# A change to a kernel

A Trainium2 kernel in Tile. Each change is traced through the code before it is run; then its result is given, and at the end why.

## The inputs

From the reference program:

~~~python
D_MODEL = 1024
BATCH = 1
SEQ = 512
DEPTH = 2
N_HEADS = 8
N_KV_HEADS = 2
HEAD_DIM = 64
ATTN_WIDTH = N_HEADS * HEAD_DIM
KV_WIDTH = N_KV_HEADS * HEAD_DIM
WINDOW = 128
BLOCK = 128
ROPE_DIM = HEAD_DIM // 4
ROPE_THETA = 500000.0
CONV_WIDTH = D_MODEL - ATTN_WIDTH
CONV_K = 3
MIX_WIDTH = ATTN_WIDTH + CONV_WIDTH
IN_WIDTH = ATTN_WIDTH + 2 * KV_WIDTH + 3 * CONV_WIDTH
SPLITS = (ATTN_WIDTH, ATTN_WIDTH + KV_WIDTH, ATTN_WIDTH + 2 * KV_WIDTH,
          ATTN_WIDTH + 2 * KV_WIDTH + CONV_WIDTH, ATTN_WIDTH + 2 * KV_WIDTH + 2 * CONV_WIDTH)
N_EXPERT_GROUPS = 4
EXPERTS_PER_GROUP = 8
N_EXPERTS = N_EXPERT_GROUPS * EXPERTS_PER_GROUP
TOP_K = 2
D_EXPERT = 512
MOE_BLOCK = 256
EPS = 1e-6
NEG_INF = -1e30
kernel_name = "hymba_style_hybrid_encoder"
_drawn_inputs = setup_inputs
def setup_inputs(seed: int = 0) -> dict:
    key = jax.random.key(seed)
    ks = jax.random.split(key, 17)
    f32 = jnp.float32
    nrm = lambda k, shape, scale: jax.random.normal(k, shape, f32) * scale
    res_scale = (2.0 * DEPTH) ** -0.5
    return {
        "x": nrm(ks[0], (BATCH, SEQ, D_MODEL), 1.0),
        "norm_mix": 1.0 + nrm(ks[1], (DEPTH, D_MODEL), 0.02),
        "w_in": nrm(ks[2], (DEPTH, D_MODEL, IN_WIDTH), D_MODEL ** -0.5),
        "attn_sink": nrm(ks[3], (DEPTH, N_HEADS), 0.5),
        "conv_w": nrm(ks[4], (DEPTH, CONV_K, CONV_WIDTH), CONV_K ** -0.5),
        "norm_attn_out": 1.0 + nrm(ks[5], (DEPTH, ATTN_WIDTH), 0.02),
        "norm_conv_out": 1.0 + nrm(ks[6], (DEPTH, CONV_WIDTH), 0.02),
        "w_out": nrm(ks[7], (DEPTH, MIX_WIDTH, D_MODEL), MIX_WIDTH ** -0.5 * res_scale),
        "norm_ffn": 1.0 + nrm(ks[8], (DEPTH, D_MODEL), 0.02),
        "w_router_group": nrm(ks[9], (DEPTH, D_MODEL, N_EXPERT_GROUPS), D_MODEL ** -0.5),
        "b_router_group": nrm(ks[10], (DEPTH, N_EXPERT_GROUPS), 0.01),
        "w_router_expert": nrm(ks[11], (DEPTH, D_MODEL, N_EXPERTS), D_MODEL ** -0.5),
        "b_router_expert": nrm(ks[12], (DEPTH, N_EXPERTS), 0.01),
        "w_expert_gate": nrm(ks[13], (DEPTH, N_EXPERTS, D_MODEL, D_EXPERT), D_MODEL ** -0.5),
        "w_expert_up": nrm(ks[14], (DEPTH, N_EXPERTS, D_MODEL, D_EXPERT), D_MODEL ** -0.5),
        "w_expert_down": nrm(ks[15], (DEPTH, N_EXPERTS, D_EXPERT, D_MODEL), D_EXPERT ** -0.5 * res_scale),
        "norm_final": 1.0 + nrm(ks[16], (D_MODEL,), 0.02),
    }
def setup_inputs(seed=0):
    import zlib
    import numpy as np
    out = dict(_drawn_inputs(seed))
    spreads = {}
    factors = {'attn_sink': 8.0,
     'norm_attn_out': 3.4,
     'norm_conv_out': 3.776,
     'norm_ffn': 2.805,
     'b_router_group': 5.68,
     'b_router_expert': 5.755,
     'norm_final': 2.864}
    for name, (base, spread) in spreads.items():
        noise = np.random.default_rng([zlib.crc32(name.encode()), seed]).standard_normal(out[name].shape)
        drawn = base * np.exp(spread * noise) if base else spread * noise
        out[name] = __import__('jax').numpy.asarray(drawn.astype(out[name].dtype))
    for name, factor in factors.items():
        out[name] = (out[name] * factor).astype(out[name].dtype)
    return out
~~~

## The kernel

This version passes the check below. Parts that the changes do not touch are left out, as marked.

~~~python
from contextlib import ExitStack
import numpy as np
import concourse.bass as bass
import concourse.tile as tile
from concourse import mybir
from concourse._compat import with_exitstack
F32 = mybir.dt.float32
F32R = mybir.dt.float32r
BF16 = mybir.dt.bfloat16
I32 = mybir.dt.int32
AF = mybir.ActivationFunctionType
OP = mybir.AluOpType
AX = mybir.AxisListType
P = 128
D = 1024
S = 512
NT = S // P
ND = D // P
DEPTH = 2
H = 8
HD = 64
E = 32
G = 4
EG = 8
DE = 512
NEG = -1e30
EPS = 1e-6
ROPE = 16
HALF = 8
FAR = 65536.0
PAIRS = [r + HALF if r < HALF else r - HALF if r < ROPE else r for r in range(32)]
STATIC = 4
BLOCKS = [
# ... lines 34 to 48 left out
NBLK = len(BLOCKS)
RANK, BASE, SLOTS, OFF, FIRST = [], [], [], [], []
for _b, _blk in enumerate(BLOCKS):
# ... lines 52 to 59 left out
    assert _o == P
assert sorted(RANK) == list(range(E)) and min(SLOTS) == 32 and RANK[:STATIC] == list(range(STATIC))
GROUPS = [(0, 1), (2,), (3, 4), (5, 6), (7, 8), (9, 10), (11, 12), (13,)]
GROUP_OF = {b: j for j, g in enumerate(GROUPS) for b in g}
WHOLE = 3
SUMS = {3: [0], 4: [1, 2], 5: [3, 4]}
MAXB = 32
NROW = 3 + 2 * E
def tiles_of(off, n):
    out = []
    while n:
        w = 128 if n >= 128 else 64 if n >= 64 else 32
        out.append((off, w))
        off, n = off + w, n - w
    return out
# ... lines 75 to 80 left out
C_N = _n
M_N = 2 * S + 3 * P
def shape_constants():
    c = np.zeros((P, C_N), np.float32)
    def put(name, v):
        a, b = _cols[name]
        c[:len(v), a:b] = v
# ... lines 88 to 101 left out
        sel[3 + n * E:3 + n * E + E, 2:] = np.eye(E)
    put("sel", sel)
    put("first", np.eye(E)[:1].T * np.ones((1, E)))
    put("rev", ones * (G - np.arange(G))[None, :])
    a, _ = _cols["rank"]
    c[:E, a] = RANK
    c[:E, a + 1] = force
    c[:E, a + 2] = SLOTS
    m = np.zeros((P, M_N), np.float32)
    pos = np.arange(S, dtype=np.float32)
    inv = np.float32(500000.0) ** (-np.arange(0, ROPE, 2, dtype=np.float32) / np.float32(ROPE))
    ang = pos[:, None] * inv[None, :].astype(np.float32)
    cos, sin = np.cos(ang).astype(np.float32), np.sin(ang).astype(np.float32)
    m[:, :S] = 1.0
    for b in (0, HD):
        for d in range(HALF):
            for r, sign in ((b + d, -1.0), (b + d + HALF, 1.0)):
                m[r, :S] = cos[:, d]
                m[r, S:2 * S] = sign * sin[:, d]
    qi, kj = np.arange(P)[:, None], np.arange(3 * P)[None, :]
    m[:, 2 * S:2 * S + 3 * P] = np.where(np.abs(kj - P - qi) <= P, 0.0, NEG)
    return np.concatenate([c, m], axis=1)
OSPLIT = [(kh, n, kk) for kh in (1, 0) for n in range(2) for kk in range(2)]
STEP = "P P K P S s T0 e T1 t1 n P R t0 w P P V v P P"
LATE = 1
PIN_MOE = NBLK
PINNED = "TG"
HEAD = ("T00 T01 T02 T03 T10 H00 T11 H01 T12 w0 H02 T13 H03 P00 T20 T30 H10 T21 T31 H11 T22 T32 H12 T23 T33 H13 w1 "
        "P01 c0 c1 c2 c3 P10 P11")
HEAD1 = ("f0 f1 f2 w0 T00 T10 H00 T01 T11 H01 f3 T02 T12 H02 T03 T13 H03 w1 P00 T20 T30 H10 T21 T31 H11 P10 "
         "T22 T32 H12 T23 T33 H13 c0 c1 c2 c3 P01 P11")
TURNS = ["BBCCDFBB", "BBBBCCBB"]
AHEAD = [2, 3]
BANKS = [["DF", "AA", "CC", "DF"], ["DF", "AA", "BB", "CC"]]
R_ATT, R_CNV, R_W, R_F, R_L = 0, 4, 8, 20, 28
N4 = 42
N2 = 6
KEEP_MIX, KEEP_OUT, KEEP_ROUTE, KEEP_FIRST, KEEP_SECOND, KEEP_PARTS, KEEP_LATE, KEEP_MOE = 28, 27, 5, 6, 8, 18, 20, 15
class Engine:
    def __init__(self, tc, engine):
        self.tc, self.engine, self.pinned = tc, engine, False
    def __getattr__(self, name):
        fn = getattr(self.engine, name)
        return (lambda *args, **kw: self.tc.keep_in_program_order(fn(*args, **kw))) if self.pinned else fn
@with_exitstack
def trunk(ctx, tc, x_d, norm_mix, w_in, attn_sink, conv_w, norm_attn_out, norm_conv_out, w_out,
          norm_ffn, w_rg, b_rg, w_re, b_re, w_gate, w_up, w_down, norm_final, consts, out, overflow=True):
    nc = tc.nc
    V, A, T, GP = (Engine(tc, e) for e in (nc.vector, nc.scalar, nc.tensor, nc.gpsimd))
    ctx.enter_context(tc.manual_schedule(engines={mybir.EngineType.SP}))
    fix = ctx.enter_context(tc.tile_pool(name="fix", bufs=1))
    t4p = ctx.enter_context(tc.tile_pool(name="t4", bufs=N4))
    t2p = ctx.enter_context(tc.tile_pool(name="t2", bufs=N2))
    smp = ctx.enter_context(tc.tile_pool(name="sm", bufs=1))
    psp = ctx.enter_context(tc.tile_pool(name="ps", bufs=2, space=bass.MemoryType.PSUM))
    def t4(shape, dt=F32):
        return t4p.tile(list(shape), dt, name="t4", tag="t4")
    def t2(shape, dt=F32):
        return t2p.tile(list(shape), dt, name="t2", tag="t2")
    def ps(tag, shape=(P, 512)):
        return psp.tile(list(shape), F32, name=tag, tag=tag, bufs=1 if tag in "DF" else 2)
    def small(name, shape, dt=F32, bufs=1):
        return smp.tile(list(shape), dt, name=name, tag=name, bufs=bufs)
    def f(ap):
        return ap.bitcast(F32)
    todo = []
    live = {}
    mem = {"held": 0, "keep": KEEP_MIX, "routed": -1, "experts": False}
    expert_of = {}
    def rows(w, n):
        return w.rearrange("(k p) c -> p k c", p=P)
    def load(key, shape, src, gate=-1):
        todo.append((key, shape, src, gate))
    FT = [("k", 4), ("v", 5), (("q", 0), 0)]
# ... lines 176 to 180 left out
        for n, (_, c) in enumerate(FT):
# ... lines 182 to 202 left out
    def expert(l, o):
        if (l, o) not in expert_of:
            expert_of[l, o] = nc.values_load(
                perm[l][o:o + 1, 0:1], engines=[mybir.EngineType.SP], min_val=0, max_val=E - 1,
                skip_runtime_bounds_check_because="a permutation of the experts' numbers")
        return expert_of[l, o]
    perm = {}
    def room(key):
        return max(mem["keep"], KEEP_MIX) if key[0] in ("in", "rope", "mask", "out") and mem["experts"] else mem["keep"]
    def pump(most=10 ** 6):
        while most and todo and mem["held"] < N4 - room(todo[-1][0]) and todo[-1][3] <= mem["routed"]:
            key, shape, src, _ = todo.pop()
            if isinstance(src, tuple):
                w, l, o, k0, k1 = src
                if o < STATIC:
                    src = w[l, o][k0:k1]
                else:
                    src = w[l][bass.ds(expert(l, o), 1), k0:k1, :].rearrange("o p f -> (o p) f")
                if len(shape) == 3:
                    src = src.rearrange("(p i) c -> p i c", i=2)
            t = t4(shape)
            nc.sync.dma_start(t[:, S:S + 3 * P] if key[0] == "mask" else t, src)
            live[key] = t
            mem["held"] += 1
            most -= 1
    def keep(n):
        mem["keep"] = n
        pump()
    def done(key):
        del live[key]
        mem["held"] -= 1
        pump()
    x = fix.tile([P, NT, D], F32, name="x")
    cst = fix.tile([P, C_N], F32, name="cst")
    nmix = DEPTH * ND
    npar = nmix + DEPTH * R_L
    par = t2([npar, P])
    sink = fix.tile([P, DEPTH, H], F32, name="sink")
    rb = fix.tile([P, DEPTH, G + E], F32, name="rb")
    wr = fix.tile([P, DEPTH, ND, G + E], F32, name="wr")
    def load_x(t):
        nc.sync.dma_start(x[:, t], x_d[0, t * P:(t + 1) * P, :])
    load_x(0)
    nc.sync.dma_start(cst[:, :P], consts[:, :P])
    nc.sync.dma_start(par[:nmix, :], norm_mix.rearrange("l (r p) -> (l r) p", p=P))
    load_x(1)
    pump(1)
    for t in range(2, NT):
        load_x(t)
    pump(5)
    nc.sync.dma_start(cst[:, P:], consts[:, P:C_N])
    gf = fix.tile([P, DEPTH, ND], F32, name="gf")
    for l in range(DEPTH):
        nc.sync.dma_start(gf[:, l].rearrange("p (c i) -> p c i", i=2), norm_ffn[l].rearrange("(c p i) -> p c i", p=P, i=2))
        b = nmix + l * R_L
        for src, o, n in ((norm_attn_out, R_ATT, 4), (norm_conv_out, R_CNV, 4), (norm_ffn, R_F, ND)):
            nc.sync.dma_start(par[b + o:b + o + n, :], src[l].rearrange("(r p) -> r p", p=P))
        nc.sync.dma_start(par[b + R_W:b + R_W + 12, :], conv_w[l].rearrange("t (r p) -> (t r) p", p=P))
    nc.sync.dma_start(sink, attn_sink[None].broadcast_to([P, DEPTH, H]))
    pump(6)
    nc.sync.dma_start(rb[:, :, :G], b_rg[None].broadcast_to([P, DEPTH, G]))
    nc.sync.dma_start(rb[:, :, G:], b_re[None].broadcast_to([P, DEPTH, E]))
    for l in range(DEPTH):
        nc.sync.dma_start(wr[:, l, :, :G], w_rg[l].rearrange("(k p) e -> p k e", p=P))
        nc.sync.dma_start(wr[:, l, :, G:], w_re[l].rearrange("(k p) e -> p k e", p=P))
    pump()
    def C(name):
        a, b = _cols[name]
        return cst[:, a:b]
    ident, iota = C("id"), C("iota")
    gx = fix.tile([P, DEPTH, ND], F32, name="gx")
    onesf = fix.tile([P, 1], F32, name="onesf")
    V.memset(onesf, 1.0 / 512)
    mhalf = fix.tile([P, 4], F32, name="mhalf")
    V.memset(mhalf, -0.5)
    onesb = fix.tile([P, P], BF16, name="onesb")
    V.memset(onesb, 1.0)
    manyb = fix.tile([P, E], BF16, name="manyb")
    V.memset(manyb, float(E))
    trib = fix.tile([P, P], BF16, name="trib")
    prm = fix.tile([P, npar], F32, name="prm")
    tr = fix.tile([P, NT, 2], F32, name="tr")
    def pin(*engines):
        for e in (V, A, T, GP):
            e.pinned = e in engines
    def late_parameters():
        was = [e for e in (V, A, T, GP) if e.pinned]
        pin(V, T)
        V.tensor_copy(trib, C("tri"))
        V.tensor_copy(tr[:, :, 0], C("tok"))
        pp = ps("F", (P, P))
        T.transpose(pp[:, :npar], par, ident[:npar, :npar])
        V.tensor_copy(prm, pp[:, :npar])
        pin(*was)
    def mixer_norms():
        pp = ps("F", (P, P))
        T.transpose(pp[:, :nmix], par[:nmix], ident[:nmix, :nmix])
        V.tensor_copy(gx.rearrange("p l k -> p (l k)"), pp[:, :nmix])
    def router_weights():
        for l in range(DEPTH):
            was = [e for e in (V, A, T, GP) if e.pinned]
            pin(V, *was)
            V.tensor_tensor(wr[:, l], wr[:, l], prm[:, nmix + l * R_L + R_F:nmix + l * R_L + R_F + ND, None].to_broadcast([P, ND, G + E]),
                            op=OP.mult)
            pin(*was)
    def transpose4(dst, srcs):
        for n, s in enumerate(srcs):
            T.transpose(dst[:, n * P:(n + 1) * P], s, ident)
    def rstd_of(mean, o, engine=GP):
        engine.tensor_scalar(o, mean, EPS, None, op0=OP.add)
        GP.tensor_tensor(o, o, mhalf[:, :o.shape[1]], op=OP.pow)
        return o
    def row_rstd(t, o=None):
        ss = small("ss", [P, 1], bufs=4)
        junk = t2([P, D], BF16)
        A.activation(junk, x[:, t], AF.Square, scale=D ** -0.5, accum_out=ss)
        return rstd_of(ss, small("rstd", [P, 1], bufs=8) if o is None else o)
    def halves_rstd(p):
        ss = small("ssh", [P, 2], bufs=4)
        for n in range(2):
            A.activation(t2([P, 512], BF16), p[n], AF.Square, scale=D ** -0.5, accum_out=ss[:, n:n + 1])
        o = small("rstd", [P, 1], bufs=8)
        GP.tensor_scalar(o, ss[:, 0:1], ss[:, 1:2], EPS, op0=OP.add, op1=OP.add)
        GP.tensor_tensor(o, o, mhalf[:, 0:1], op=OP.pow)
        return o
    def split(src, scale, hi, lo, engine=V):
        if scale is None:
            A.activation(hi, src, AF.Copy)
            engine.tensor_sub(lo, src, f(hi))
        else:
            A.activation(hi, src, AF.Copy, scale=scale)
            V.scalar_tensor_tensor(lo, src, scale, f(hi), op0=OP.mult, op1=OP.subtract)
    def chunk(t, k):
        c = k // 2
        return x[:, t, c * 256:(c + 1) * 256].rearrange("p (q i) -> p i q", i=2)[:, k % 2]
    wsp = {}
    def wsplit(l, n):
        hi, lo = t4([P, ND, P], F32R), t4([P, ND, P], F32R)
        split(live["in", l, n], None, hi, lo, GP if n < 2 and n + l else V)
        wsp[n] = (hi, lo)
        done(("in", l, n))
    def mixer(l, before):
        b0 = nmix + l * R_L
        g_att, g_cnv = prm[:, b0 + R_ATT:b0 + R_ATT + 4], prm[:, b0 + R_CNV:b0 + R_CNV + 4]
        cw = prm[:, b0 + R_W:b0 + R_W + 12].rearrange("p (t c) -> p t c", t=3)
        hhi, hlo = ([t4([P, 2, S], F32R) for _ in range(ND // 2)] for _ in range(2))
        pin(V, A, T)
        def proj(n, p, k0, k1, s=slice(0, S)):
            hi, lo = wsp[n]
            for k in range(k0, k1):
                a, b = hhi[k // 2][:, k % 2, s], hlo[k // 2][:, k % 2, s]
                T.matmul(p[:, s], hi[:, k], a, start=k == 0, stop=False)
                T.matmul(p[:, s], hi[:, k], b, start=False, stop=False)
                T.matmul(p[:, s], lo[:, k], a, start=False, stop=k == ND - 1)
        pp, hp = {}, {}
        rsv = small("rsv", [P, 3, NT])
        tags = list(TURNS[l])
        def stage(what, a, b):
            if what == "f":
                p = before(a)
                if p:
                    A.activation(x[:, a, :512], p[0], AF.Copy)
                    V.tensor_copy(x[:, a, 512:], p[1])
            elif what == "T":
                key = a // 2, b
                if key not in hp:
                    hp[key] = ps(tags.pop(0), (P, 2, 2 * P))
                for i in range(2):
                    T.transpose(hp[key][:, i, a % 2 * P:(a % 2 + 1) * P], x[:, a, (2 * b + i) * P:(2 * b + i + 1) * P], ident)
            elif what == "H":
                p, s = hp.pop((a, b)), slice(a * 2 * P, (a + 1) * 2 * P)
                for i in range(2):
                    split(p[:, i], gx[:, l, 2 * b + i:2 * b + i + 1], hhi[b][:, i, s], hlo[b][:, i, s])
            elif what == "w":
                wsplit(l, a)
            elif what == "P":
                if a not in pp:
                    pp[a] = ps("A")
                proj(a, pp[a], 0, ND, slice(b * 256, b * 256 + 256))
            else:
                A.activation(t2([P, D], BF16), x[:, a], AF.Square, scale=D ** -0.5, accum_out=rsv[:, 0, a:a + 1])
                if a == NT - 1:
                    rstd_of(rsv[:, 0], rsv[:, 1])
                    GP.tensor_mul(rsv[:, 2], rsv[:, 1], rsv[:, 1])
        if l == 0:
            mixer_norms()
        for what in (HEAD, HEAD1)[l].split():
            stage(what[0], int(what[1]), int((what + "0")[2]))
        pin()
        rope, mask = live["rope", l], live["mask", l][:, S:S + 3 * P]
        sq_row = live["mask", l][:, :S]
        cos, sin = rope[:, 0], rope[:, 1]
        st, q = {}, {}
        k2, kl = (t4([P, 2, S], F32R) for _ in range(2))
        v2 = t4([P, NT, 2, 2, HD], F32R)
        yc = [t4([P, 2, S]) for _ in range(2)]
        ya = [t4([P, 2, S]) for _ in range(2)]
        SM, PT, Y = {}, {}, {}
        def half(n):
            return slice(n * HD, (n + 1) * HD)
        pend = []
        def flush():
            while pend:
                pend.pop(0)()
        def normed():
            w = ps("C")
            for t in range(NT):
                T.matmul(w[:, t * P:(t + 1) * P], rsv[:, 1, t:t + 1].to_broadcast([P, P]), ident, start=t == 0,
                         stop=t == NT - 1, skip_group_check=True)
            V.tensor_mul(cos, cos, w)
            V.tensor_mul(sin, sin, w)
            A.activation(sq_row, w, AF.Square)
        pend.append(normed)
        def roped(p, scale, use):
            a, b = t2([P, S]), t2([P, S])
            A.activation(a, p, AF.Copy, scale=scale)
            def rest():
                V.stream_shuffle(b, a, PAIRS)
                GP.tensor_mul(a, a, cos)
                V.tensor_mul(b, b, sin)
                V.tensor_add(a, a, b)
                use(a)
            pend.append(rest)
        def take_k(a):
            for g in range(2):
                r, o = half(g), half(1 - g)
                A.activation(k2[r, g], a[r], AF.Copy)
                V.tensor_sub(kl[r, g], a[r], f(k2[r, g]))
                GP.tensor_copy(k2[o, g], f(k2[r, g]))
                GP.tensor_copy(kl[o, g], f(kl[r, g]))
        def take_q(j, a):
            q[j] = t4([P, 2, S], F32R)
            for hf in range(2):
                r, o = half(hf), half(1 - hf)
                A.activation(q[j][r, hf], a[r], AF.Copy)
                V.tensor_sub(q[j][o, hf], a[r], f(q[j][r, hf]))
        def take_v(a):
            w = ps("A")
            transpose4(w, [a[:, t * P:(t + 1) * P] for t in range(NT)])
            w = w.rearrange("p (t g c) -> p t g c", t=NT, g=2)
            for t in range(NT):
                split(w[:, t], rsv[:, 1, t:t + 1], v2[:, t, :, 0], v2[:, t, :, 1])
        def take(what, p):
            if what == "k":
                roped(p, 1.0, take_k)
            elif what == "v":
                a = t2([P, S])
                A.activation(a, p, AF.Copy)
                pend.append(lambda: take_v(a))
            elif what[0] == "q":
                roped(p, HD ** -0.5, lambda a: take_q(what[1], a))
            elif what[0] == "u":
                st["u"] = t2([P, S])
                V.tensor_mul(st["u"], p, sq_row)
            elif what[0] == "c":
                cu = t4([P, S + 2])
                GP.memset(cu[:, 0:1], 0.0)
                GP.memset(cu[:, S + 1:S + 2], 0.0)
                c, v = what[1], st["u"]
                V.tensor_mul(cu[:, 1:S + 1], p, v)
                A.activation(v, cu[:, 1:S + 1], AF.Copy, scale=cw[:, 1, c:c + 1])
                V.scalar_tensor_tensor(v, cu[:, 0:S], cw[:, 0, c:c + 1], v, op0=OP.mult, op1=OP.add)
                V.scalar_tensor_tensor(v, cu[:, 2:S + 2], cw[:, 2, c:c + 1], v, op0=OP.mult, op1=OP.add)
            else:
                c = what[1]
                V.tensor_mul(yc[c // 2][:, c % 2], p, st["u"])
                sums("c", c, yc[c // 2][:, c % 2])
        ssp = ps("F", (P, 2, NT))
        sqs = t4([P, 2, S])
        def sums(kind, c, y):
            n = 0 if kind == "c" else 1
            if c == 0:
                A.activation(sqs[:, n], y, AF.Square)
                return
            sq = t2([P, S])
            A.activation(sq, y, AF.Square)
            GP.tensor_add(sqs[:, n], sqs[:, n], sq)
            if c < 3:
                return
            def rest():
                for t in range(NT):
                    T.matmul(ssp[:, n, t:t + 1], sqs[:, n, t * P:(t + 1) * P], onesf, start=n == 0 and t == 0,
                             stop=True, skip_group_check=True)
            pend.append(rest)
        def half_rstd(n):
            if n not in rr_of:
                flush()
                o = small("rr", [P, NT], bufs=2)
                if n:
                    rstd_of(ssp[:, n], o, V)
                else:
                    V.tensor_mul(o, ssp[:, n], rsv[:, 2])
                    rstd_of(o, o, V)
                    V.tensor_mul(o, o, rsv[:, 1])
                rr_of[n] = o
            return rr_of[n]
        def span(i):
            return max(i - 1, 0), min(i + 1, NT - 1)
        def scores(u):
            j, i = u
            k0, k1 = span(i)
            w = (k1 - k0 + 1) * P
            nb = small("nb", [P, 4, 2], bufs=3)
            sm = t4([P, 2, 3 * P])
            sp = []
            for hf in range(2):
                s = ps("C")
                g, qs, ks = j // 2, slice(i * P, (i + 1) * P), slice(k0 * P, (k1 + 1) * P)
                T.matmul(s[:, :w], q[j][:, hf, qs], k2[:, g, ks], start=True, stop=False)
                T.matmul(s[:, :w], q[j][:, hf, qs], kl[:, g, ks], start=False, stop=True)
                sp.append(s)
            SM[u] = (sm, nb, sp)
        def greatest(u):
            j, i = u
            k0, k1 = span(i)
            w, m0 = (k1 - k0 + 1) * P, (k0 - i + 1) * P
            sm, nb, sp = SM[u]
            for hf in range(2):
                h = 2 * j + hf
                V.tensor_tensor_reduce(sm[:, hf, :w], sp[hf][:, :w], mask[:, m0:m0 + w], 1.0,
                                       sink[:, l, h:h + 1], OP.add, OP.max, nb[:, 0, hf:hf + 1])
            V.tensor_scalar(nb[:, 1], nb[:, 0], -1.0, None, op0=OP.mult)
            V.tensor_add(nb[:, 3], sink[:, l, 2 * j:2 * j + 2], nb[:, 1])
        def exps(u):
            k0, k1 = span(u[1])
            w = (k1 - k0 + 1) * P
            sm, nb, _ = SM[u]
            for hf in range(2):
                A.activation(sm[:, hf, :w], sm[:, hf, :w], AF.Exp, bias=nb[:, 1, hf:hf + 1],
                             accum_out=nb[:, 2, hf:hf + 1])
            A.activation(nb[:, 3], nb[:, 3], AF.Exp)
        def normalise(u):
            k0, k1 = span(u[1])
            w = (k1 - k0 + 1) * P
            sm, nb, _ = SM[u]
            V.tensor_add(nb[:, 2], nb[:, 2], nb[:, 3])
            V.reciprocal(nb[:, 2], nb[:, 2])
            for hf in range(2):
                V.tensor_scalar(sm[:, hf, :w], sm[:, hf, :w], nb[:, 2, hf:hf + 1], None, op0=OP.mult)
        def turn(u, hf):
            k0, k1 = span(u[1])
            n = k1 - k0 + 1
            if hf == 0:
                PT[u] = t4([P, 2, 3 * P], F32R), t4([P, 2, 3 * P], F32R), {}
            w = PT[u][2][hf] = ps("B")
            transpose4(w, [SM[u][0][:, hf, b * P:(b + 1) * P] for b in range(n)])
        def turned(u, hf):
            k0, k1 = span(u[1])
            n = k1 - k0 + 1
            split(PT[u][2][hf][:, :n * P], None, *(m[:, hf, :n * P] for m in PT[u][:2]))
            if hf:
                del SM[u]
        def values(u):
            j, i = u
            k0, k1 = span(i)
            hi, lo, _ = PT.pop(u)
            y, g = ps("D", (P, 2, P)), j // 2
            Y[u] = y
            for b in range(k1 - k0 + 1):
                c = slice(b * P, (b + 1) * P)
                T.matmul(y, v2[:, k0 + b, g].rearrange("p a c -> p (a c)"), hi[:, :, c], start=b == 0, stop=False,
                         skip_group_check=True)
                T.matmul(y[:HD], v2[:, k0 + b, g, 0], lo[:, :, c], start=False, stop=b == k1 - k0, skip_group_check=True)
        def valued(u):
            j, i = u
            y, s = Y.pop(u), slice(i * P, (i + 1) * P)
            yl = small("yl", [P, P])
            for hf in range(2):
                A.activation(yl[half(hf)], y[HD:, hf], AF.Copy)
                V.tensor_add(ya[j // 2][half(hf), j % 2, s], y[:HD, hf], yl[half(hf)])
            if i == NT - 1:
                sums("a", j, ya[j // 2][:, j % 2])
                del q[j]
        units = {}
        for j in range(4):
            for i in range(NT):
                units[4 + 4 * j + i] = (j, i)
        def step(n, parts, ahead, before):
            a, b = units.get(n), units.get(n - 1)
            for what in STEP.split():
                m = what[0]
                if m == "P":
                    parts.pop(0)()
                elif m == "K":
                    before()
                elif m == "R" and n != 1:
                    flush()
                elif m == "w":
                    ahead()
                elif m in "Ssen" and a:
                    {"S": scores, "s": greatest, "e": exps, "n": normalise}[m](a)
                elif m in "Tt" and b:
                    {"T": turn, "t": turned}[m](b, int(what[1]))
                elif m in "Vv" and b:
                    {"V": values, "v": valued}[m](b)
        wo, rr_of, yhi, ylo = {}, {}, {}, {}
        def ysplit(kh, c):
            n = c // 2
            if c % 2 == 0:
                yhi[kh, n], ylo[kh, n] = (t4([P, 2, S], F32R) for _ in range(2))
            y, g = ((ya, g_att), (yc, g_cnv))[kh]
            split(y[n][:, c % 2], g[:, c:c + 1], yhi[kh, n][:, c % 2], ylo[kh, n][:, c % 2])
        def osplit(kh, n, kk):
            hi, lo = t4([P, 2, S], F32R), t4([P, 2, S], F32R)
            split(live["out", l, kh, n, kk], None, hi, lo, GP)
            wo[kh, n, kk] = (hi, lo)
            done(("out", l, kh, n, kk))
        nf = len(FT)
        PINS = [dict(T=T, V=V, A=A, G=GP)[c] for c in PINNED]
        pin(*PINS)
        def last():
            pass
        for n in range(nf):
            p = pp[n] if n in pp else ps("A")
            def ahead():
                if n + 2 < nf:
                    pin(*(PINS if n >= 2 else [V, A, T]))
                    wsplit(l, n + 2)
                    pin(*PINS)
                else:
                    osplit(*OSPLIT[n + 2 - nf])
                if l == 0 and n == 2:
                    late_parameters()
                if l == 0 and n == 10:
                    router_weights()
            def part(k):
                if n not in pp:
                    proj(n, p, k, k + 1)
                if n == nf - 1 and k > 4:
                    ysplit(1, k - 5)
            step(n, [lambda k=k: part(k) for k in range(ND)], ahead, last)
            def last(n=n, p=p):
                take(FT[n][0], p)
                del wsp[n]
# ... lines 637 to 640 left out
        def out_part(kh, n, t, rr):
            p = ps("A")
            s = slice(t * P, (t + 1) * P)
            def part(k0, k1):
                for k in range(k0, k1):
                    hi, lo = wo[kh, n, k // 2]
                    yh, yl = (m[kh, k // 2][:, k % 2, s] for m in (yhi, ylo))
                    T.matmul(p, yh, hi[:, k % 2], start=k == 0, stop=False)
                    T.matmul(p, yh, lo[:, k % 2], start=False, stop=False)
                    T.matmul(p, yl, hi[:, k % 2], start=False, stop=k == 3)
                if k1 == 4:
                    xs = x[:, t, n * 512:(n + 1) * 512]
                    V.scalar_tensor_tensor(xs, p, rr()[:, t:t + 1], xs, op0=OP.mult, op1=OP.add)
            return part
        def out_group(*a):
            out_part(*a)(0, 4)
# ... lines 657 to 666 left out
        def ra():
            return half_rstd(1)
# ... lines 669 to 672 left out
        for t in range(e):
# ... lines 674 to 684 left out
            rt.mean(t)
        pin(T, A, GP)
        part = out_part(0, 0, e, ra)
        part(0, 2)
# ... lines 689 to 691 left out
        part(2, 4)
        pin(T, A, GP, V)
        for kh in range(2):
            rt.logits(e - 1, kh)
# ... lines 696 to 713 left out
        rt.ranks(e)
        counts(rt.st)
        rt.gather(e - 1, 1)
        for kh in range(2):
            rt.gather(e, kh)
        return rt.st
    def router(l):
        L = small("L", [P, NT, G + E])
# ... lines 722 to 731 left out
        rk = ps("D", (P, NT, E))
        xp, xt, lg, pg = {}, {}, [], {}
        ss2 = small("ss2", [P, 2])
        class rt:
            def mean(t, n=None):
                if n is None:
                    row_rstd(t, tr[:, t, 1:2])
                    return
                junk = t2([P, 512], BF16)
                A.activation(junk, x[:, t, n * 512:(n + 1) * 512], AF.Square, scale=D ** -0.5, accum_out=ss2[:, n:n + 1])
                if n:
                    o = tr[:, t, 1:2]
                    GP.tensor_scalar(o, ss2[:, 0:1], ss2[:, 1:2], EPS, op0=OP.add, op1=OP.add)
                    GP.tensor_tensor(o, o, mhalf[:, 0:1], op=OP.pow)
            def turn(t, kh):
                p = ps("B")
                transpose4(p, [x[:, t, (kh * 4 + k) * P:(kh * 4 + k + 1) * P] for k in range(4)])
                xp[t, kh] = p
            def taken(t, kh, engine=A):
                xt[t, kh] = t2([P, 4, P])
                p = xp.pop((t, kh)).rearrange("p (k t) -> p k t", k=4)
                if engine is A:
                    A.activation(xt[t, kh], p, AF.Copy)
                else:
                    V.tensor_copy(xt[t, kh], p)
            def logits(t, kh):
                if not lg:
                    lg.append(ps("C", (P, NT, G + E)))
                w = xt.pop((t, kh))
                for k in range(4):
                    T.matmul(lg[0][:, t], w[:, k], wr[:, l, kh * 4 + k], start=t == 0 and kh == 0 and k == 0,
                             stop=kh == 1 and k == 3, skip_group_check=True)
            def choose(t):
                V.scalar_tensor_tensor(L[:, t], lg[0][:, t], tr[:, t, 1:2], rb[:, l], op0=OP.mult, op1=OP.add)
                w = small("w4", [P, 2, G], bufs=2)
                V.tensor_reduce(v[:, 0, t:t + 1], L[:, t, :G], axis=AX.X, op=OP.max)
                V.scalar_tensor_tensor(w[:, 0], L[:, t, :G], v[:, 0, t:t + 1], rev, op0=OP.is_ge, op1=OP.mult)
                V.tensor_reduce(v[:, 3, t:t + 1], w[:, 0], axis=AX.X, op=OP.max)
                V.tensor_scalar(w[:, 1], rev, v[:, 3, t:t + 1], 1.0, op0=OP.is_equal, op1=OP.subtract)
                V.scalar_tensor_tensor(me[:, t].rearrange("p (g e) -> p g e", g=G),
                                       w[:, 1, :, None].to_broadcast([P, G, EG]), -NEG,
                                       L[:, t, G:].rearrange("p (g e) -> p g e", g=G), op0=OP.mult, op1=OP.add)
                V.max(m8[:, t], me[:, t])
                V.max_index(i8[:, t], m8[:, t], me[:, t])
                V.tensor_scalar(oh1[:, t], io32, i8[:, t, 0:1], None, op0=OP.is_equal)
                V.scalar_tensor_tensor(ab[:, t], io32, i8[:, t, 1:2], oh1[:, t], op0=OP.is_equal, op1=OP.add)
            def ranks(t):
                V.tensor_scalar(far[:, t], ab[:, t, :n0], -FAR, FAR, op0=OP.mult, op1=OP.add)
                for u in range(t):
                    T.matmul(rk[:, t], onesb, ab[:, u], start=u == 0, stop=False)
                T.matmul(rk[:, t], trib, ab[:, t], start=t == 0, stop=True)
                for e in range(n0):
                    V.tensor_scalar(oh[:, t, OFF[e]:OFF[e] + SLOTS[e]], iota[:, :SLOTS[e]], rk[:, t, e:e + 1],
                                    far[:, t, e:e + 1], op0=OP.subtract, op1=OP.is_equal)
                V.tensor_scalar(oh2[:, t], io32, i8[:, t, 1:2], None, op0=OP.is_equal)
            def gather(t, kh):
                if t == 0:
                    pg[kh] = ps("FC"[kh], (P, 4, P))
                for k in range(4):
                    T.matmul(pg[kh][:, k], chunk(t, kh * 4 + k), oh[:, t], start=t == 0 and k == 0,
                             stop=t == NT - 1, skip_group_check=True)
            st = dict(ranks=ranks, gather=gather, pg=pg, L=L, v=v, oh1=oh1, oh2=oh2, wk=wk, me=me, ge=ge, rks=rks, gt=gt, ab=ab, m8=m8, oh=oh, rk=rk)
        return rt
    def counts(q):
        ab = q["ab"]
        a0 = _cols["rank"][0]
        p = ps("B", (P, 4 + E))
        kc, kr = p[:, :4], p[:, 4:]
        T.matmul(kc[:E, 0:1], ident[:E, :E], cst[:E, a0 + 1:a0 + 2], start=True, stop=False)
        for t in range(NT):
            T.matmul(kc[:E, 0:1], ab[:, t], manyb[:, 0:1], start=False, stop=t == NT - 1)
        T.matmul(kr[:E], C("first")[:E], C("force")[:E], start=True, stop=False)
        for t in range(NT):
            T.matmul(kr[:E], manyb, ab[:, t], start=False, stop=t == NT - 1)
        q.update(kc=kc, kr=kr)
    def order(l, q):
# ... lines 808 to 811 left out
        above = small("above", [E, E], BF16)
        V.tensor_scalar(above, kr[:E], sc[:, 0:1], None, op0=OP.is_lt)
        rp = ps("B", (P, E))
        T.matmul(rp, onesb[:E], above, start=True, stop=True)
        mt = small("mt", [E, E])
        V.tensor_scalar(mt, rp[:E], cst[:E, a0:a0 + 1], None, op0=OP.is_equal)
        pf = small("pf", [E, E])
        V.tensor_tensor(pf, mt, iota[:E, :E], op=OP.mult)
        V.tensor_reduce(sc[:, 1:2], pf, axis=AX.X, op=OP.add)
        pm = small("perm", [E, 1], I32, bufs=2)
        V.tensor_copy(pm, sc[:, 1:2])
        perm[l] = pm
        mem["routed"] = l
        q.update(sc=sc, mt=mt)
    def route(l, q):
        v, rk, rks, ge, sv, mt = q["v"], q["rk"], q["rks"], q["ge"], q["me"], q["mt"]
        V.tensor_copy(rks, rk)
        bp = ps("D", (P, 3, E))
        for n, name in enumerate(("slots", "base", "order")):
            T.matmul(bp[:, n], C(name)[:E].to_broadcast([E, P]), mt, start=True, stop=True)
        bc = [bp[:, n, None, :].to_broadcast([P, NT, E]) for n in range(3)]
        V.tensor_tensor(ge, rks, bc[0], op=OP.is_ge)
        V.scalar_tensor_tensor(sv, ge, FAR, rks, op0=OP.mult, op1=OP.add)
        V.tensor_tensor(sv, sv, bc[1], op=OP.add)
        for t in range(NT):
            for n, oh in ((0, q["oh1"]), (1, q["oh2"])):
                V.tensor_tensor_reduce(q["wk"][:, t], sv[:, t], oh[:, t], 1.0, 0.0, OP.mult, OP.add, v[:, 16 + n, t:t + 1])
        rows_b = small("rowsb", [P, 2, E])
        V.tensor_copy(rows_b[:, 0], bp[:, 0])
        V.tensor_copy(rows_b[:, 1], bp[:, 2])
        q.update(rows=rows_b)
    def gates(q):
        v, wk, m8 = q["v"], q["wk"], q["m8"]
        def col(n):
            return v[:, n, :]
        w = small("g4", [P, NT, G])
        V.tensor_tensor(w, q["L"][:, :, :G], v[:, 0, :, None].to_broadcast([P, NT, G]), op=OP.subtract)
        A.activation(w, w, AF.Exp)
        V.tensor_tensor(col(8), m8[:, :, 1], m8[:, :, 0], op=OP.subtract)
        A.activation(col(8), col(8), AF.Exp)
        V.tensor_reduce(col(1), w, axis=AX.X, op=OP.add)
        V.reciprocal(col(2), col(1))
        V.tensor_scalar(col(9), col(8), 1.0, None, op0=OP.add)
        V.reciprocal(col(9), col(9))
        V.tensor_tensor(col(10), col(2), col(9), op=OP.mult)
        V.tensor_tensor(col(11), col(10), col(8), op=OP.mult)
        gt = q["gt"]
        io32 = iota[:, None, :E].to_broadcast([P, NT, E])
        ob = q["rows"][:, 1, None, :].to_broadcast([P, NT, E])
        for n, oh in ((0, q["oh1"]), (1, q["oh2"])):
            V.tensor_tensor(wk, oh, ob, op=OP.mult)
            V.tensor_reduce(col(18 + n), wk, axis=AX.X, op=OP.add)
            V.tensor_tensor(wk, io32, v[:, 18 + n, :, None].to_broadcast([P, NT, E]), op=OP.is_equal)
            V.tensor_tensor(gt if n == 0 else wk, wk, v[:, 10 + n, :, None].to_broadcast([P, NT, E]), op=OP.mult)
        V.tensor_add(gt, gt, wk)
        return gt
    def past(q):
        ab, sc = q["ab"], q["sc"]
        cn = ps("B", (P, 4))
        a0 = _cols["rank"][0]
        for t in range(NT):
            T.matmul(cn[:E, 0:1], ab[:, t], onesb[:, 0:1], start=t == 0, stop=t == NT - 1)
        T.matmul(cn[:E, 1:2], q["mt"], cst[:E, a0 + 2:a0 + 3], start=True, stop=True)
        V.tensor_copy(sc[:, 3:4], cn[:E, 1:2])
        V.tensor_tensor(sc[:, 2:3], cn[:E, 0:1], sc[:, 3:4], op=OP.subtract)
        V.tensor_scalar(sc[:, 5:6], sc[:, 2:3], 0.0, None, op0=OP.is_gt)
        for b in range(1, 4):
            V.tensor_scalar(sc[:, 6:7], sc[:, 2:3], float(P * b), None, op0=OP.is_gt)
            V.tensor_tensor(sc[:, 5:6], sc[:, 5:6], sc[:, 6:7], op=OP.add)
        nbb = t2([E, P])
        V.tensor_copy(nbb, sc[:, 5:6].to_broadcast([E, P]))
        return nbb
    def places(q, nbb):
        v, oh1, oh2, wk = (q[n] for n in ("v", "oh1", "oh2", "wk"))
        def col(n):
            return v[:, n, :]
        bp = ps("B", (P, E + 1))
        T.matmul(bp, nbb, C("below")[:E], start=True, stop=True)
        bs = small("bs", [P, E + 1])
        V.tensor_copy(bs, bp)
        rb_ = small("rowso", [P, E])
        V.scalar_tensor_tensor(rb_, bs[:, :E], float(P), q["rows"][:, 0], op0=OP.mult, op1=OP.subtract)
        V.tensor_scalar(rb_, rb_, 1.0, None, op0=OP.add)
        ov = q["me"]
        V.tensor_tensor(ov, q["rks"], rb_[:, None, :].to_broadcast([P, NT, E]), op=OP.add)
        V.tensor_tensor(ov, ov, q["ge"], op=OP.mult)
        for n, oh in ((0, oh1), (1, oh2)):
            V.tensor_tensor(wk, oh, ov, op=OP.mult)
            V.tensor_reduce(col(20 + n), wk, axis=AX.X, op=OP.add)
            V.tensor_scalar(col(20 + n), col(20 + n), -1.0, None, op0=OP.add)
# ... lines 902 to 905 left out
        V.tensor_reduce(et, eb, axis=AX.X, op=OP.add)
# ... lines 907 to 910 left out
    def spill(l, q, et, nblk):
        v, xs = q["v"], q["xs"]
        def col(n):
            return v[:, n, :]
        jc = small("jc", [P, 1])
        V.memset(jc, 0.0)
        wbuf = [t4([P, D]) for _ in range(4)]
        with tc.If(nblk > 0), tc.For_i(0, nblk, 1):
            e1 = small("e1", [1, MAXB])
            V.tensor_scalar(e1, iota[0:1, :MAXB], jc[0:1, 0:1], None, op0=OP.is_equal)
            V.tensor_tensor(e1, e1, et, op=OP.mult)
            ef = small("ef", [1, 1])
            V.tensor_reduce(ef, e1, axis=AX.X, op=OP.add)
# ... lines 924 to 928 left out
            js = small("js", [P, 1])
            V.tensor_scalar(js, jc, float(P), None, op0=OP.mult)
            for n in range(2):
                V.tensor_scalar(sl[:, n], col(20 + n), js, None, op0=OP.subtract)
            oh = t2([P, NT, P], F32R)
            og = t2([P, NT, P])
            wk1 = t2([P, NT, P])
            for t in range(NT):
                V.tensor_scalar(oh[:, t], iota[:, :P], sl[:, 0, t:t + 1], None, op0=OP.is_equal)
                V.tensor_scalar(wk1[:, t], iota[:, :P], sl[:, 1, t:t + 1], None, op0=OP.is_equal)
                V.tensor_scalar(og[:, t], f(oh[:, t]), v[:, 10, t:t + 1], None, op0=OP.mult)
                V.scalar_tensor_tensor(og[:, t], wk1[:, t], v[:, 11, t:t + 1], og[:, t], op0=OP.mult, op1=OP.add)
                V.tensor_tensor(oh[:, t], f(oh[:, t]), wk1[:, t], op=OP.add)
            hg, hr = t4([P, ND, P]), t4([P, D])
            for n in range(2):
                p = ps("B")
                for t in range(NT):
                    for i in range(2):
                        T.matmul(p, oh[:, t], xs[t][i][:, n * 4:(n + 1) * 4].rearrange("p c q -> p (c q)"),
                                 start=t == 0 and i == 0, stop=t == NT - 1 and i == 1)
                V.tensor_copy(hr[:, n * 512:(n + 1) * 512], p)
            so = small("so", [P, 2])
# ... lines 951 to 953 left out
                p = ps("B")
# ... lines 955 to 958 left out
            pg, pu = ps("A"), ps("A")
# ... lines 960 to 970 left out
            p = ps("B")
# ... lines 972 to 984 left out
                p = ps("B")
# ... lines 986 to 994 left out
    def moe(l, before):
        hg, tg, yy, ohq = {}, {}, {}, {}
        g_ffn = gf[:, l]
        st = {}
        def onehot(j):
            b, w = GROUPS[j][0], len(GROUPS[j]) * P
            sq = small("sq", [P, 2, NT], bufs=2)
            GP.tensor_scalar(sq, q["v"][:, 16:18, :], -float(b * P), None, op0=OP.add)
            oh = t4([P, NT, 2 * P], F32R)
            io = iota[:, :w]
            for t in range(NT):
                V.tensor_scalar(oh[:, t, :w], io, sq[:, 0, t:t + 1], None, op0=OP.is_equal)
                V.scalar_tensor_tensor(oh[:, t, :w], io, sq[:, 1, t:t + 1], f(oh[:, t, :w]), op0=OP.is_equal, op1=OP.add)
            ohq[j] = oh
        def gather1(b, c0, c1):
            if c0 == 0:
                hg[b] = t4([P, ND, P])
            j = GROUP_OF[b]
            s = (b - GROUPS[j][0]) * P
            for c in range(c0, c1, 2):
                p = ps("B", (P, 2, P))
                for cc in range(2):
                    for t in range(NT):
                        T.matmul(p[:, cc], chunk(t, c + cc), f(ohq[j][:, t, s:s + P]), start=t == 0, stop=t == NT - 1)
                for cc in range(2):
                    A.activation(hg[b][:, c + cc], p[:, cc], AF.Copy, scale=g_ffn[:, c + cc:c + cc + 1])
        def parts(t):
            xt = x[:, t].rearrange("p (c q i) -> p c i q", c=4, i=2)
            hi, lo = t4([P, 4, 2, P], F32R), t4([P, 4, 2, P], F32R)
            A.activation(hi, xt, AF.Copy)
            V.tensor_sub(lo, xt, f(hi))
            q["xs"][t] = [m.rearrange("p c i q -> p (c i) q") for m in (hi, lo)]
        def gather(j, c):
            b, w = GROUPS[j][0], len(GROUPS[j]) * P
            if c % 4 == 0:
                hg.setdefault(b, []).append(t4([P, 4, 2 * P]))
            p = ps("B", (P, 2, 2 * P))
            for cc in range(2):
                for t in range(NT):
                    for i in range(2):
                        T.matmul(p[:, cc, :w], q["xs"][t][i][:, c + cc], ohq[j][:, t, :w], start=t == 0 and i == 0,
                                 stop=t == NT - 1 and i == 1)
            for cc in range(2):
                A.activation(hg[b][c // 4][:, c % 4 + cc, :w], p[:, cc, :w], AF.Copy, scale=g_ffn[:, c + cc:c + cc + 1])
        def hidden(b, k):
            if b < WHOLE:
                return hg[b][:, k]
            b0 = GROUPS[GROUP_OF[b]][0]
            return hg[b0][k // 4][:, k % 4, (b - b0) * P:(b - b0 + 1) * P]
        def table():
            tab = st["tab"] = t2([P, NT, NROW], F32R)
            V.tensor_copy(tab[:, :, 0:2], tr)
            V.tensor_sub(tab[:, :, 2], tr[:, :, 1], f(tab[:, :, 1]))
            V.tensor_copy(tab[:, :, 3:3 + E], st["gt"])
            V.tensor_sub(tab[:, :, 3 + E:], st["gt"], f(tab[:, :, 3:3 + E]))
        def rows_of(j):
            w = len(GROUPS[j]) * P
            p = ps("B", (P, 2 * P))
            for t in range(NT):
                T.matmul(p[:NROW, :w], st["tab"][:, t], ohq[j][:, t, :w], start=t == 0, stop=t == NT - 1)
            st["rows"] = t2([NROW, 2 * P])
            A.activation(st["rows"][:, :w], p[:NROW, :w], AF.Copy)
        def slots(j):
            m = len(GROUPS[j])
            p = ps("B", (P, 2, 2 + E))
            for n in range(m):
                T.matmul(p[:, n], st["rows"][:, n * P:(n + 1) * P], C("sel")[:NROW], start=True, stop=True)
            g = small("tg", [P, 2, 3], bufs=4)
            V.tensor_copy(g[:, :m, :2], p[:, :m, :2])
            for n, b in enumerate(GROUPS[j]):
                tg[b] = g[:, n]
                for o in range(FIRST[b], FIRST[b] + len(BLOCKS[b])):
                    for s, w in tiles_of(OFF[o], SLOTS[o]):
                        V.tensor_copy(g[s:s + w, n, 2:3], p[s:s + w, n, 2 + o:3 + o])
# ... lines 1069 to 1072 left out
            pg, pu = ps("A"), ps("A")
# ... lines 1074 to 1091 left out
            p = ps("B")
# ... lines 1093 to 1112 left out
        def combine(b, t, tags="DF"):
            yhi, ylo, gm = yy[b]
            for n in range(2):
                s = slice(n * 512, (n + 1) * 512)
                p = ps(tags[n])
                T.matmul(p, gm[:, t * P:(t + 1) * P], yhi[:, s], start=True, stop=False)
                T.matmul(p, gm[:, t * P:(t + 1) * P], ylo[:, s], start=False, stop=True)
                V.tensor_add(x[:, t, s], x[:, t, s], p)
        sums = {}
        def begin(t):
            sums[t] = [ps(tag) for tag in BANKS[l][t]]
            for n in range(2):
                T.matmul(sums[t][n], ident, x[:, t, n * 512:(n + 1) * 512], start=True, stop=False)
        def finish(t):
            yhi, ylo, gm = yy[NBLK - 1]
            if t not in sums:
                begin(t)
            for n in range(2):
                s = slice(n * 512, (n + 1) * 512)
                T.matmul(sums[t][n], gm[:, t * P:(t + 1) * P], yhi[:, s], start=False, stop=False)
                T.matmul(sums[t][n], gm[:, t * P:(t + 1) * P], ylo[:, s], start=False, stop=True)
            return sums[t]
# ... lines 1135 to 1141 left out
        def rest():
            route(l, q)
            onehot(0)
            st["gt"] = gates(q)
            table()
        def first():
            gather1(1, 0, 2)
            rows_of(0)
            gather1(1, 2, 4)
            slots(0)
        def both(*what):
            return lambda: [fn() for fn in what]
        def all_parts():
            mem["keep"] = KEEP_PARTS
            for t in range(NT):
                parts(t)
# ... lines 1158 to 1201 left out
    def nothing(t):
        pass
    before = nothing
    for l in range(DEPTH):
        before = moe(l, before)
# ... lines 1207 to 1219 left out
_INS = ["x", "norm_mix", "w_in", "attn_sink", "conv_w", "norm_attn_out", "norm_conv_out", "w_out", "norm_ffn",
        "w_router_group", "b_router_group", "w_router_expert", "b_router_expert", "w_expert_gate", "w_expert_up",
        "w_expert_down", "norm_final"]
_OUTS = [((1, S, D), "float32")]
def build(shapes, **kw):
    import concourse.bacc as _bacc
    nc = _bacc.Bacc("TRN2", target_bir_lowering=False, num_devices=1)
    args = []
    for name in _INS + ["consts"]:
        args.append(nc.dram_tensor(f"in_{name}_dram", shapes[f"in_{name}_dram"], F32, kind="ExternalInput").ap())
    for i, (shape, dtype) in enumerate(_OUTS):
        args.append(nc.dram_tensor(f"out_{i}_dram", shape, mybir.dt.from_np(np.dtype(dtype)), kind="ExternalOutput").ap())
    with tile.TileContext(nc, schedule_with_timeline_sim=True) as tc:
        trunk(tc, *args, **kw)
    return nc
def kernel(**inputs):
    from concourse.bass_utils import run_bass_kernel_spmd as _run
    arrays = {f"in_{name}_dram": np.ascontiguousarray(inputs[name]) for name in _INS}
    arrays["in_consts_dram"] = shape_constants()
    nc = build({k: a.shape for k, a in arrays.items()})
    res = _run(nc, [arrays], core_ids=[0])
    return res.results[0]["out_0_dram"]
~~~

## The check

Each version is built for the chip and then run in the instruction-level simulator with its race detector on. The run must end, and the outputs must be finite and agree with the reference within bounds. A version can fail by a data race, a semaphore race, a deadlock, NaN or inf, wrong values, a read of memory that it has not written, or a refusal by the build. The simulator fills memory that was never written with NaN and refuses most reads of bytes that still belong to an earlier tile. Tile gives a tile its slot at its first write; tiles of one tag take their slots in the order in which the code first writes them, while other ready work may be reordered; a deadlock over slots is found when the kernel is built.

## Change 1, to the kernel above

~~~diff
--- before.py
+++ after.py
@@ -126,10 +126,10 @@
 LATE = 1
 PIN_MOE = NBLK
 PINNED = "TG"
-HEAD = ("T00 T01 T02 T03 T10 H00 T11 H01 T12 w0 H02 T13 H03 P00 T20 T30 H10 T21 T31 H11 T22 T32 H12 T23 T33 H13 w1 "
-        "P01 c0 c1 c2 c3 P10 P11")
-HEAD1 = ("f0 f1 f2 w0 T00 T10 H00 T01 T11 H01 f3 T02 T12 H02 T03 T13 H03 w1 P00 T20 T30 H10 T21 T31 H11 P10 "
-         "T22 T32 H12 T23 T33 H13 c0 c1 c2 c3 P01 P11")
+HEAD = ("z40 T00 T01 T02 T03 z08 T10 H00 T11 H01 T12 w0 H02 T13 H03 w1 z16 P00 T20 T30 H10 T21 T31 H11 T22 T32 H12 T23 T33 "
+        "H13 P01 P10 P11")
+HEAD1 = ("z12 f0 f1 f2 w0 T00 T10 H00 T01 T11 H01 f3 T02 T12 H02 T03 T13 H03 w1 P00 T20 T30 H10 T21 T31 H11 P10 "
+         "T22 T32 H12 T23 T33 H13 P01 P11")
 TURNS = ["BBCCDFBB", "BBBBCCBB"]
 AHEAD = [2, 3]
 BANKS = [["DF", "AA", "CC", "DF"], ["DF", "AA", "BB", "CC"]]
@@ -232,6 +232,7 @@
         del live[key]
         mem["held"] -= 1
         pump()
+    fix.tile([P, 32], F32, name="gap")
     x = fix.tile([P, NT, D], F32, name="x")
     cst = fix.tile([P, C_N], F32, name="cst")
     nmix = DEPTH * ND
@@ -277,6 +278,7 @@
     V.memset(mhalf, -0.5)
     onesb = fix.tile([P, P], BF16, name="onesb")
     V.memset(onesb, 1.0)
+    A.activation(small("ss", [P, 1], bufs=4), onesf, AF.Copy)
     manyb = fix.tile([P, E], BF16, name="manyb")
     V.memset(manyb, float(E))
     trib = fix.tile([P, P], BF16, name="trib")
@@ -371,8 +373,11 @@
                     T.transpose(hp[key][:, i, a % 2 * P:(a % 2 + 1) * P], x[:, a, (2 * b + i) * P:(2 * b + i + 1) * P], ident)
             elif what == "H":
                 p, s = hp.pop((a, b)), slice(a * 2 * P, (a + 1) * 2 * P)
+                g = [gx[:, l, 2 * b + i:2 * b + i + 1] for i in range(2)]
                 for i in range(2):
-                    split(p[:, i], gx[:, l, 2 * b + i:2 * b + i + 1], hhi[b][:, i, s], hlo[b][:, i, s])
+                    A.activation(hhi[b][:, i, s], p[:, i], AF.Copy, scale=g[i])
+                for i in range(2):
+                    V.scalar_tensor_tensor(hlo[b][:, i, s], p[:, i], g[i], f(hhi[b][:, i, s]), op0=OP.mult, op1=OP.subtract)
             elif what == "w":
                 wsplit(l, a)
             elif what == "P":
@@ -380,14 +385,18 @@
                     pp[a] = ps("A")
                 proj(a, pp[a], 0, ND, slice(b * 256, b * 256 + 256))
             else:
-                A.activation(t2([P, D], BF16), x[:, a], AF.Square, scale=D ** -0.5, accum_out=rsv[:, 0, a:a + 1])
-                if a == NT - 1:
-                    rstd_of(rsv[:, 0], rsv[:, 1])
-                    GP.tensor_mul(rsv[:, 2], rsv[:, 1], rsv[:, 1])
-        if l == 0:
-            mixer_norms()
+                z = ps("B", (P, P))
+                for _ in range(10 * a + b):
+                    T.matmul(z, onesb, onesb, start=True, stop=True)
+        def squares():
+            for t in range(NT):
+                A.activation(t2([P, D], BF16), x[:, t], AF.Square, scale=D ** -0.5, accum_out=rsv[:, 0, t:t + 1])
+            rstd_of(rsv[:, 0], rsv[:, 1])
+            GP.tensor_mul(rsv[:, 2], rsv[:, 1], rsv[:, 1])
         for what in (HEAD, HEAD1)[l].split():
             stage(what[0], int(what[1]), int((what + "0")[2]))
+            if l == 0 and what == "z40":
+                mixer_norms()
         pin()
         rope, mask = live["rope", l], live["mask", l][:, S:S + 3 * P]
         sq_row = live["mask", l][:, :S]
@@ -453,7 +462,8 @@
                 roped(p, HD ** -0.5, lambda a: take_q(what[1], a))
             elif what[0] == "u":
                 st["u"] = t2([P, S])
-                V.tensor_mul(st["u"], p, sq_row)
+                A.activation(st["u"], p, AF.Copy)
+                GP.tensor_mul(st["u"], st["u"], sq_row)
             elif what[0] == "c":
                 cu = t4([P, S + 2])
                 GP.memset(cu[:, 0:1], 0.0)
@@ -585,8 +595,10 @@
                     parts.pop(0)()
                 elif m == "K":
                     before()
-                elif m == "R" and n != 1:
+                elif m == "R" and n > 2:
                     flush()
+                elif m == "R" and n == 1:
+                    squares()
                 elif m == "w":
                     ahead()
                 elif m in "Ssen" and a:
@@ -595,6 +607,8 @@
                     {"T": turn, "t": turned}[m](b, int(what[1]))
                 elif m in "Vv" and b:
                     {"V": values, "v": valued}[m](b)
+            if n == 2:
+                flush()
         wo, rr_of, yhi, ylo = {}, {}, {}, {}
         def ysplit(kh, c):
             n = c // 2
~~~

### Trace

1. The hunks, in order.
   - `HEAD` and `HEAD1`: `z` entries added, `c0`..`c3` removed, and `w1` in `HEAD` moved ahead of `P00`. This touches the order of PE work and PSUM tags B, C, D, F.
   - `fix.tile([P, 32], F32, name="gap")`: 128 bytes per partition in pool `fix`.
   - `A.activation(small("ss", ...), onesf, AF.Copy)`: writes one slot of tag `ss` (4 slots) and reads `onesf`.
   - Stage `H`: two ACT writes of `hhi`, then two DVE writes of `hlo`.
   - Stage `else`: allocates `z = ps("B", (P, P))` and issues `10 * a + b` matmuls. `squares()` takes over the row sums into `rsv`. `mixer_norms()` moves to after `z40`.
   - `u`: PSUM copied to `st["u"]` by ACT, then multiplied on GpSimd by `sq_row`.
   - `step`: flush at `R` only for n > 2, squares at `R` of n = 1, and a flush at the end of n = 2.

2. Parsing of the new entries. `stage(what[0], int(what[1]), int((what + "0")[2]))` gives `z40` a=4, b=0, so 40 matmuls. `z08` gives 8, `z16` gives 16 and `z12` gives 12. None has a count of zero. Operands: `onesb` is BF16 [128,128] and the output is F32 [128,128], 512 bytes within a 2 KiB bank, with both flags set on every matmul. `V.memset(onesb, 1.0)` is written before the mixer is traced. The operands are legal and initialised, and nobody reads `z`, so its values do not matter.

3. Slots of PSUM. `ps` gives `bufs=1 if tag in "DF" else 2`: A, B and C have two banks each, D and F one each, eight in all, which fills PSUM. Tag B therefore has exactly two slots, and `z` shares them with the transposes.

4. Layer 0 by hand. `tags = list(TURNS[0])` is B B C C D F B B.
   - `z40`: first B tile. Its only accessors are its 40 matmuls, so its slot is free once they end.
   - `mixer_norms()`: tag F. The transpose is followed by a DVE copy, so the bank is released before F is popped for `T21`.
   - `T00`: key (0,0), pops B. B now has `z40` and hp(0,0).
   - `T01`: key (0,1), pops B. It takes the slot that `z40` frees. B now has hp(0,0) and hp(0,1).
   - `T02`, `T03`: keys (0,2) and (0,3), both slots of C.
   - `z08`: `ps("B", (P, P))`, a fourth B tile. It needs a slot from hp(0,0) or hp(0,1).

5. Can hp(0,0) be released before `z08` first writes? Its accessors are the two transposes of `T00`, the two of `T10` (a=1, key `a // 2` = 0, b=0, columns 128..255), and the ACT and DVE reads of `H00` (`p = hp.pop((a, b))`). In `HEAD`, `T10` and `H00` come after `z08`: "T03 z08 T10 H00". A tile's release depends on all its accessors, so hp(0,0) holds its bank until `T10` and `H00` are done. The same holds for hp(0,1), whose remaining accessors are `T11` and `H01`, later still.

6. Could `T10` overtake `z08` on the PE? `T` is an `Engine` wrapper, and `pin(V, A, T)` stands before the stages in `mixer`. With `pinned` true, every instruction passes through `tc.keep_in_program_order(...)`. The matmuls of `z08` and the transposes of `T10` are both issued through `T`. Neither `mixer_norms` nor `stage` unpins it, and `pin()` comes only after the whole `HEAD` loop. The scheduler may reorder ready work elsewhere, but not this pair.

7. The cycle follows. The first matmul of `z08` waits for a B slot. A B slot needs `H00` (or `H01`). `H00` reads the columns that `T10` writes. `T10` is held behind `z08` by program order on the PE. No other B tile can be released, because `z40` already gave its slot to `T01`. Timing does not enter, and a deadlock over slots is found when the kernel is built.

8. Does `z16` have the same fault? By then `H00`..`H03` have read all four first tiles, so both B slots can drain, and `T20` takes D. It would close. `z12` stands first in `HEAD1`, before any hp tile of layer 1, so no mixer tile holds B; `f` stages come after it. Tiles left by the previous layer have their readers earlier in program order as far as the printed code shows.

9. Stage `H`. For both i, `hhi` is written by ACT before DVE reads `f(hhi[b][:, i, s])`, the same slices as in `split`. `p[:, i]` is read by both engines in one bank. The Trainium skill's PSUM page warns that ACT and DVE on one bank × quadrant collide, but Tile serialises a same-bank pair within a tensor. No fault here.

10. `squares()` and its readers. `rsv[:, 1]` is read by `normed` and `take_v`, both in `pend`. At n = 1, `R` runs `squares()` and not `flush()`. At n = 2, `R` does nothing and the trailing `if n == 2: flush()` runs. The first flush is therefore traced after the writes of `rsv[:, 0]`, `[:, 1]` and `[:, 2]`. `normed` is first in the list, so `cos` and `sin` are scaled before the first `roped` rest. Layer 1's `f` stages write `x` before `squares()` reads it, and no printed write of `x` falls between. `take_v` at that flush wants an A bank: p(2) holds one, and p(1) was read by the ACT copy in `take`, so the other can drain.

11. The `u` path. `A.activation(st["u"], p, AF.Copy)` moves PSUM data into SBUF, and `GP.tensor_mul` then touches only SBUF. GpSimd cannot access PSUM, and it does not here. `sq_row` is written by `normed` in the first flush. The exact position of the `u` entries in `FT` is left out, but units and projections beyond q0 follow that flush if they stand at n ≥ 3, since `take` then runs at step 4 or later.

12. The small additions. `gap` has no writer and no reader. `ss` at start-up is written from `onesf`, which `V.memset` has filled, and is not read. 128 bytes is small growth, and a total cannot be formed from the printed lines. Whether the builder objects to a tile that is never written is not shown.

13. Weighing. The only certain fault is at `z08`: two B slots are held by half-filled transpose tiles whose completion is pinned behind the matmul that wants a third. It is met on every schedule and before any value is produced. The forecast is a deadlock over PSUM slots, reported by the build.

Verdict before the run: it deadlocks (chance of passing: 4 in 100).

### Result

The version deadlocked.

~~~text
DeadlockException: Deadlock detected!
Tile jc_11505 (needed by I-11506, InstMemset from kernel.py::930) is waiting for a slot of tag 'jc' (without tag= or offset=, a tile's tag is its name) of pool 'sm' (bufs=1); all of that tag's slots are held by jc_5709.
Tile B_211 (needed by I-212, InstMatmult from kernel.py::145) is waiting for a slot of tag 'B' (without tag= or offset=, a tile's tag is its name) of pool 'ps' (bufs=2); all of that tag's slots are held by B_199, B_202.
If the tiles on a line above must be live at the same time, raise bufs= for their tag or give some of them another tag.
  line 1253, in kernel: nc = build({k: a.shape for k, a in arrays.items()})
  line 1246, in build: with tile.TileContext(nc, schedule_with_timeline_sim=True) as tc:
~~~

## Trying a fix

Steps 5 to 7 found this fault. B_211, wanted by matmult I-212, is the tile of `z08`; B_199 and B_202 are the half-filled tiles of `T00` and `T01`. The `jc` line likely only follows. Layer 0's filler needs a bank that `HEAD` leaves free: tag A.

~~~diff
--- before.py
+++ after.py
@@ -386,5 +386,5 @@
                 proj(a, pp[a], 0, ND, slice(b * 256, b * 256 + 256))
             else:
-                z = ps("B", (P, P))
+                z = ps("A" if l == 0 else "B", (P, P))
                 for _ in range(10 * a + b):
                     T.matmul(z, onesb, onesb, start=True, stop=True)
~~~

In layer 0 the three fillers come before `P00`, the first other user of A, and each needs only its own matmuls to release its bank. Layer 1 keeps B because `BANKS[0]` gives A to sums likely open before `f1`. No space is added. The remaining risk is a fault in the later hunks, such as `squares` or the postponed flush, which this deadlock hid; their printed order looks sound, so a pass is likely. Chance of passing: 86 in 100.

The patched version passed the check.

The build and the simulator accept all of change 1 with the filler's tag altered in layer 0, so the stall at `z08` is gone; the patched version was not run on a chip. The patch cures the fault and drops no filler matmul. The try's remark on sums open before `f1` rests partly on left-out lines. The pass bears out its reading of the `jc` line, since that wait is gone too and only the filler's tag changed. `z16` on tag B and `z12` on tag A were not run, and no hunk was tested alone.

## Why change 1 failed

The rule that decides the case is that a slot is freed only after all accessors of its tile, and pinned PE work cannot pass a waiting instruction. It comes from how Tile releases tiles and from `pin(V, A, T)` in the code. Before change 1 there was no `z`, and layer 0's third B tile came at `T22`, after `H00` and `H01`, the last readers of the first two.

On a chip. The build stops while the instructions are being ordered, so no program exists and nothing reaches a chip.

The trace in hindsight. Steps 4 to 7 decided it, and they hold. The pass of the patched version, which keeps the late `squares()` call with its four `t2` tiles, the flush after n = 2, the ACT then GpSimd `u` path and the unwritten `gap`, settles those doubts for the simulator. It also settles `z12` on tag B, which in step 8 rested on left-out lines, as the place of `u` did in step 11. Step 8's reading of `z16` on tag B stays untested, since the patched version moves it to A. Step 10 gave no count of `t2` slots for the four squares.

To carry over. When work that takes a new tile is put into a pinned sequence, list the tiles of that tag that still have accessors to come at that point. If they hold every slot and each has an accessor that comes later in the same pinned order, or that waits for one that does, the build deadlocks.
